# A change to a kernel

A Trainium2 kernel in raw Bass. Each change is traced through the code before it is run; then its result is given, and at the end why.

## The inputs

From the reference program:

~~~python
D_MODEL = 1024
BATCH = 1
SEQ = 1024
DEPTH = 1
DEC_BATCH = 1
DEC_SEQ = 64
PAST_LEN = 256
CHUNK = 64
D_MIX = D_MODEL
HEAD_DIM = 64
N_HEADS = (D_MIX // 2) // HEAD_DIM
N_KV_HEADS = 2
WINDOW = 128
N_PREV_CHUNKS = WINDOW // CHUNK
C_CONV = D_MIX - N_HEADS * HEAD_DIM
CONV_WIDTH = 31
N_GROUPS = 4
EXPERTS_PER_GROUP = 8
N_EXPERTS = N_GROUPS * EXPERTS_PER_GROUP
TOP_K = 2
D_EXPERT = D_MODEL // 2
PLE_DIM = 256
MOE_BLOCK = 128
EPS = 1e-6
Q_W = N_HEADS * HEAD_DIM
KV_W = N_KV_HEADS * HEAD_DIM
D_IN = Q_W + 2 * KV_W + 2 * C_CONV
IN_SPLITS = (Q_W, Q_W + KV_W, Q_W + 2 * KV_W, Q_W + 2 * KV_W + C_CONV)
kernel_name = 'hybrid_swa_conformer_hmoe_stream_step'
~~~

The reference program's inputs, by name, type and shape:

~~~text
x_prompt: float32 [1, 1024, 1024]
x_sample: float32 [1, 64, 1024]
p_prompt: float32 [1, 1, 1024, 256]
p_sample: float32 [1, 1, 64, 256]
cache_k: float32 [1, 1, 128, 2, 64]
cache_v: float32 [1, 1, 128, 2, 64]
state_conv: float32 [1, 1, 30, 512]
g_mix: float32 [1, 1024]
w_in: float32 [1, 1024, 1792]
g_q: float32 [1, 64]
g_k: float32 [1, 64]
sinks: float32 [1, 8]
w_dw: float32 [1, 31, 512]
b_dw: float32 [1, 512]
g_cn: float32 [1, 512]
b_cn: float32 [1, 512]
w_pw: float32 [1, 512, 512]
b_pw: float32 [1, 512]
g_oa: float32 [1, 512]
g_oc: float32 [1, 512]
w_out: float32 [1, 1024, 1024]
g_ffn: float32 [1, 1024]
w_coarse: float32 [1, 1024, 4]
b_coarse: float32 [1, 4]
w_fine: float32 [1, 4, 1024, 8]
b_fine: float32 [1, 4, 8]
w_e_gate: float32 [1, 32, 1024, 512]
w_e_up: float32 [1, 32, 1024, 512]
w_e_down: float32 [1, 32, 512, 1024]
g_ple: float32 [1, 1024]
w_ple_gate: float32 [1, 1024, 1024]
w_ple_proj: float32 [1, 256, 1024]
~~~

## The kernel

This version passes the check below. Parts that the changes do not touch are left out, as marked.

~~~python
from contextlib import ExitStack
import concourse.bass as bass
from concourse import mybir
ALU = mybir.AluOpType
ACT = mybir.ActivationFunctionType
AX = mybir.AxisListType
F32 = mybir.dt.float32
F32R = mybir.dt.float32r
BF16 = mybir.dt.bfloat16
I32 = mybir.dt.int32
P = 128
D = 1024
SEQ, SAMPLE = 1024, 64
TOKENS = SEQ + SAMPLE
NT = SEQ // P + 1
TS = NT - 1
KD = D // P
HD = 64
NH, NKV = 8, 2
QW, KVW = NH * HD, NKV * HD
C = 512
# ... lines 22 to 31 left out
PLE = 256
EPS = 1e-6
NEG = -1e30
CH = 2048
# ... lines 36 to 43 left out
def rows_of(t):
    return P if t < TS else SAMPLE
def build_step(nc, a, o):
    ctx = ExitStack()
    with ctx:
        def sem(name):
            return ctx.enter_context(nc.semaphore(name))
        CONST, B_SIZE = 1524, 8576
        RAW_MOE = 6 * CH
        mem = ctx.enter_context(nc.sbuf_tensor("mem", [P, CONST + NT * D + RAW_MOE + B_SIZE], F32))
# ... lines 54 to 56 left out
        ps = ctx.enter_context(nc.psum_tensor("ps", [P, 8, 512], F32))
# ... lines 58 to 62 left out
        def bank(b, n=512):
            return ps[:, b, 0:n]
        def banks2(b):
            return ps[:, b:b + 2, :].rearrange("p b n -> p (b n)")
        ident = take(P)
# ... lines 68 to 95 left out
        R = take(NT * D).rearrange("p (t n) -> p t n", t=NT)
# ... lines 97 to 101 left out
        S = take(4 * 2 * P)
        qT = take(NH * P)
        pT = take(D)
# ... lines 105 to 112 left out
        raw = [mem[:, A0 + CH * i:A0 + CH * (i + 1)] for i in range(6)]
        B0 = top[0] = A0 + RAW_MOE
        xb = [take(D) for _ in range(2)]
        gmix = take(D)
# ... lines 117 to 128 left out
        top[0] = B0 + 2 * D
        scr = take(2 * C)
        bpw, goc = take(C), take(C)
        gffn = take(D)
        hb = [take(D) for _ in range(2)]
        hT = take(D)
# ... lines 135 to 163 left out
        assert top[0] - NT * EPG >= B0 + 2 * D
        assert top[0] <= B0 + B_SIZE, top[0] - B0
        top[0] = B0
        xs = [take(D) for _ in range(2)]
        th = take(DE)
        y = take(D)
        graw = take(CH)
        wproj = take(CH)
        assert top[0] <= B0 + B_SIZE
        raw += [graw, wproj]
        top[0] = A0
        yb = [[take(D) for _ in range(2)] for _ in range(3)]
        xn3 = [take(D) for _ in range(2)]
        fin = [take(D) for _ in range(2)]
# ... lines 178 to 187 stand in the diff
        s_ld = sem("small_inputs_in")
        s_st = sem("conv_state_in")
# ... lines 190 to 201 left out
        s_xl = sem("x_lo")
        s_z = sem("projected")
# ... lines 204 to 227 left out
        s_zk = sem("last_glu_products")
        s_zero = sem("conv_pads_zero")
# ... lines 230 to 242 stand in the diff
        s_crs = sem("conv_rstd")
        s_cn = sem("conv_normed")
# ... lines 245 to 256 left out
        s_x1 = sem("mixer_residual")
# ... lines 258 to 262 left out
        s_hT = sem("hT_ready")
        s_rl = sem("router_products")
        s_lg = sem("router_logits")
# ... lines 266 to 269 left out
        s_mraw = [sem(f"expert_chunk_in_{c}") for c in range(6)] + [sem("spilled_down_in")] * 2
# ... lines 271 to 290 left out
        s_go = sem("pool_passed")
        g_idx, g_gath, g_use = sem("ovf_indices"), sem("ovf_gathered"), sem("ovf_chunk_used")
# ... lines 293 to 299 stand in the diff
        s_3r = sem("x2_rstd")
        s_3n = sem("x2_normed")
# ... lines 302 to 305 left out
        s_3th = sem("ple_tanh")
        s_3pt = sem("p_transposed")
        s_3pT = sem("pT3_ready")
        s_3p = sem("ple_proj_products")
        s_3m = sem("ple_gated")
# ... lines 311 to 323 left out
        PW0 = KD * GLU0
        glu, qkv_w = ([(w_in[:, 2 * i:2 * i + 2, GLU0:], 2 * i * D) for i in range(4)],
                      [(w_in[:, 2 * i:2 * i + 2, 0:GLU0], 2 * i * GLU0) for i in range(4)])
        mixer_chunks = glu + qkv_w[0:1] + [(w_pw, PW0)] + qkv_w[1:4] + [(w_out[:, 2 * i:2 * i + 2, :], 2 * i * D) for i in range(4)]
# ... lines 328 to 330 left out
        def chunk_buffer(j):
# ... lines 332 to 341 left out
            return raw1[i].rearrange("p (a n) -> p a n", n=D), s_raw[i], 1 if j < 2 else 6 + (j - 9) // 2
# ... lines 343 to 352 left out
        def mixer_hi(eng, j):
# ... lines 354 to 356 left out
            nc.scalar.activation(chunk_view(j, 0), buffer, ACT.Copy).then_inc(s_whi, 1)
        def lo_part(which, out, hi, full):
            return which.tensor_tensor(out, full, hi.bitcast(F32), ALU.subtract)
# ... lines 360 to 364 left out
        def split_product(out, act_hi, act_lo, w_at, first, last):
            nc.tensor.matmul(out, act_hi, whl[:, 0, w_at], start=first, stop=False)
            nc.tensor.matmul(out, act_hi, whl[:, 1, w_at], start=False, stop=False)
            return nc.tensor.matmul(out, act_lo, whl[:, 0, w_at], start=False, stop=last)
# ... lines 369 to 371 left out
            return a["x_prompt"][0, t * P:(t + 1) * P, :] if t < TS else a["x_sample"][0]
        def x_phase(t):
# ... lines 374 to 379 stand in the diff
            with eng.If(count > 2):
                with eng.Fori(1, NOVF - 1) as j:
                    with eng.If(count > j + 1):
                        block_of(j)
        gbuf = [graw, raw[4], raw[5]]
# ... lines 385 to 405 left out
        def _(sp):
            def load_x(n):
                t = n % NT
                if n >= 2:
                    if n < 20:
                        sp.wait_ge(s_xt, 2 * n - 2)
                    else:
                        sp.wait_ge(s_x1, n - 19)
                sp.dma_start(xb[n % 2][0:rows_of(t), :], x_phase(t) if n < NT else x_source(t)).then_inc(s_x[n % 2], 16)
# ... lines 415 to 443 left out
            for row, name in enumerate(("b_dw", "g_cn", "b_cn")):
                sp.dma_start(taps_in[TAPS + row:TAPS + row + 1, :], a[name]).then_inc(s_st, 16)
            sp.dma_start(vb[:, 3, :], a["cache_v"][0, 0].rearrange("t g d -> t (g d)")).then_inc(s_cv, 16)
            for n in range(2, 2 * NT):
# ... lines 448 to 475 left out
                if n == NT + 1:
# ... lines 477 to 483 left out
                    sp.dma_start(o["new_conv_sample"][0, 0], u2[SAMPLE - HALO:SAMPLE, :]).then_inc(s_uos, 16)
# ... lines 485 to 506 left out
            def expert_chunk(e, c):
                w = (gate_v, gate_v, up_v, up_v, down_v, down_v)[c]
                w = w[e] if isinstance(e, int) else w[bass.ds(e, 1)].rearrange("e a b -> (e a) b")
                w = w.rearrange("(p k) n -> p k n", p=P)
# ... lines 511 to 520 stand in the diff
                if t == 0:
                    for c in (0, 1):
                        sp.wait_ge(s_wlv, SPLIT_JOBS - c)
                        sp.dma_start(raw_view(c), expert_chunk(0, c)).then_inc(s_mraw[c], 16)
                sp.wait_ge(s_h, t + 1)
                sp.dma_start(H[t * P:(t + 1) * P], hb[t % 2]).then_inc(s_hst[t % 2], 16)
# ... lines 527 to 532 stand in the diff
            for c in range(4):
                load_expert_chunk(1, c, job(0, c) + 1)
# ... lines 535 to 543 left out
            for c in (4, 5):
                sp.dma_start(raw[c + 2].rearrange("p (k n) -> p k n", k=2), expert_chunk(spilled, c)).then_inc(s_mraw[c + 2], 16)
            w_gate = a["w_ple_gate"][0].rearrange("(k p) n -> p k n", p=P)
# ... lines 547 to 554 stand in the diff
                    sp.wait_ge(g_use, 6 * j + c + 1)
                    sp.dma_start(gbuf[c % 3].rearrange("p (k n) -> p k n", k=4 if c < 4 else 2), expert_chunk(e, c)).then_inc(g_raw[c % 3], 16)
            n_ovf = sp.value_load(novf[0:1, 0:1].bitcast(I32), min_val=0, max_val=NOVF)
# ... lines 558 to 581 stand in the diff
                    sp.wait_ge(s_3f, q + 1)
                    dst = o["y_prompt"][0, q * P:(q + 1) * P] if q < TS else o["y_sample"][0]
# ... lines 584 to 587 left out
        def _(pool):
            last_pow = []
            def rstd(dst, src, scale, signal, count, eps=EPS):
# ... lines 591 to 594 left out
                link(pool, "pool", nc.gpsimd.tensor_scalar(ms[:, 0:n], src, scale, eps, ALU.mult, ALU.add))
                nc.gpsimd.tensor_tensor(dst, ms[:, 0:n], neghalf[:, 0:n], ALU.pow).then_inc(signal, 1)
            link(pool, "pool", nc.gpsimd.memset(ident, 0.0))
            nc.gpsimd.affine_select(out=ident, in_=ident, compare_op=ALU.not_equal, fill=1.0, base=0,
# ... lines 599 to 602 left out
            def x_rstd(n):
                pool.wait_ge(s_ss, n + 1)
                if n < NT:
                    rstd(rsx[:, n:n + 1], ssx[:, n:n + 1], 4.0 / D, s_rs, n + 1, 4.0 * EPS)
                else:
                    rstd(rs2[:, n - NT:n - NT + 1], ss2[:, n - NT:n - NT + 1], 1.0 / D, s_rs, n + 1)
            def sample_taps(first, last):
# ... lines 610 to 618 left out
                if first < TAPS <= last:
                    pool.sem_inc(s_convs, 1)
            def conv_neg_mean(i):
                pool.wait_ge(s_cs, i + 1)
                at = slice(2 * i, min(2 * i + 2, NT))
                nc.gpsimd.tensor_scalar(nmean[:, at], nmean[:, at], -1.0 / C, None, ALU.mult).then_inc(s_cnm, 1)
            def conv_rstd(i):
                at = slice(2 * i, min(2 * i + 2, NT))
# ... lines 627 to 658 left out
            for t in range(NT):
                pool.wait_ge(s_hs, t + 1)
                pool.wait_ge(s_h, t)
                rstd(r1, ss1, 1.0 / D, s_hr, t + 1)
# ... lines 663 to 677 left out
            def gather(b, signal):
                nc.gpsimd.indirect_dma_start(out=xs[b], out_offset=None, in_=H,
                                             in_offset=bass.IndirectOffsetOnAxis(ap=idxg_cur[b].bitcast(I32), axis=0),
                                             bounds_check=TOKENS - 1, oob_is_err=False).then_inc(signal, 16)
            def scatter(b, signal):
                nc.gpsimd.indirect_dma_start(out=Y, out_offset=bass.IndirectOffsetOnAxis(ap=idxs_cur[b].bitcast(I32), axis=0),
                                             in_=y, in_offset=None, bounds_check=2 * TOKENS - 1,
# ... lines 685 to 748 left out
        def _(act):
            def square_sum(src, junk, out, signal):
                nc.scalar.activation(junk, src, ACT.Square, accum_out=out).then_inc(signal, 1)
# ... lines 752 to 759 left out
            def x_hi(n, half, b):
                act.wait_ge(s_xt, 2 * n + half + 1)
                nc.scalar.activation(ahl[:, n % 2, 0, half * C:(half + 1) * C], bank(b), ACT.Copy).then_inc(s_xh, 1)
# ... lines 763 to 770 left out
            for t in range(NT):
# ... lines 772 to 777 left out
                nc.scalar.activation(pT[:, 0:C], bank(3 + 2 * (t % 2)), ACT.Tanh).then_inc(s_th, 1)
                if t == 0:
                    act.wait_ge(s_stt, 1)
                    nc.scalar.activation(uT[:, :, 0:HALO], ps[:, 7, 0:KC * HALO].rearrange("p (c n) -> p c n", c=KC),
                                         ACT.Copy).then_inc(s_stt, 1)
                    nc.scalar.activation(kcache[0:HD, :], ps[0:HD, 7, KC * HALO:KC * HALO + NKV * P], ACT.Copy).then_inc(s_stt, 1)
                    nc.scalar.activation(convw.rearrange("p c j -> p (c j)"), ps[:, 7, TAPS_AT:TAPS_AT + KC * CROWS], ACT.Copy).then_inc(s_stt, 1)
                    nc.scalar.activation(lnh, ps[:, 7, TAPS_AT:TAPS_AT + KC * CROWS].rearrange("p (c j) -> p c j", c=KC)[:, :, TAPS + 1:CROWS],
                                         ACT.Copy, scale=0.5).then_inc(s_stt, 1)
            def phases_in_place(k):
                act.wait_ge(s_Ut, k + 1)
                nc.scalar.activation(U[:, 4 * k:4 * k + 4, BACK:BACK + P], bank(4 + k % 2).rearrange("p (g n) -> p g n", g=4),
                                     ACT.Copy).then_inc(s_U, 1)
# ... lines 791 to 795 left out
            nc.scalar.activation(uT[:, :, HALO:HALO + SAMPLE], bank(6).rearrange("p (c n) -> p c n", c=KC)[:, :, 0:SAMPLE],
                                 ACT.Copy).then_inc(s_uT, 1)
            for j in range(4, J_OUT):
                mixer_hi(act, j)
            def square_qk(t):
# ... lines 801 to 805 left out
                nc.scalar.activation(qkn[:, 0:QW + KVW], banks2(2)[:, 0:QW + KVW], ACT.Square).then_inc(s_sq, 1)
                nc.scalar.activation(vb[:, t % 3, :], banks2(2)[:, QW + KVW:GLU0], ACT.Copy).then_inc(s_v, 1)
            def exps(t, hf):
                act.wait_ge(s_nm, 2 * t + hf + 1)
                lo = P if t == 0 else 0
# ... lines 811 to 815 left out
            def pt_copy(t, hf):
                act.wait_ge(s_pt, 2 * t + hf + 1)
                lo = P if t == 0 else 0
                act_out = pT.rearrange("p (h k) -> p h k", h=4)[:, :, lo:2 * P]
                nc.scalar.activation(act_out, banks2(4).rearrange("p (h k) -> p h k", h=4)[:, :, lo:2 * P], ACT.Copy).then_inc(s_pT, 1)
# ... lines 821 to 826 left out
            def conv_tanh(u):
# ... lines 828 to 830 left out
                if u < 8:
                    c = u % 4
                    nc.scalar.activation(c_t[u % 4], bank(2 + u % 2), ACT.Tanh, bias=lnh[:, c, 1:2], scale=lnh[:, c, 0:1]).then_inc(s_cth, 1)
                else:
                    for c in range(KC):
                        at = slice(c * P, (c + 1) * P)
                        nc.scalar.activation(c_t[0][:, at], bank(0)[:, at], ACT.Tanh, bias=lnh[:, c, 1:2], scale=lnh[:, c, 0:1]).then_inc(s_cth, 1)
            def swish_hi(u):
                act.wait_ge(s_c2, u + 1)
                nc.scalar.activation(swish_at(u)[0], c_t[u % 4], ACT.Copy).then_inc(s_ch, 1)
            square_qk(0)
            for t in range(NT + 1):
# ... lines 843 to 846 left out
                if t < NT:
                    act.wait_ge(s_qkt, t + 1)
                    nc.scalar.activation(qT[0:HD, :], banks2(4)[0:HD, :], ACT.Copy).then_inc(s_qT, 1)
                    src = ps[0:HD, 6, 0:NKV * P].rearrange("p (g k) -> p g k", g=NKV)
                    nc.scalar.activation(kTb[0:HD, t % 2, :, P:2 * P], src, ACT.Copy).then_inc(s_kT, 1)
                    if t < TS - 1:
                        nc.scalar.activation(kTb[0:HD, (t + 1) % 2, :, 0:P], src, ACT.Copy).then_inc(s_kT, 1)
                    if t == TS - 1:
                        nc.scalar.activation(kTb[0:HD, (t + 1) % 2, :, 0:P], kcache[0:HD, :].rearrange("p (g k) -> p g k", g=NKV),
                                             ACT.Copy).then_inc(s_kT, 1)
# ... lines 857 to 873 left out
                if t == TS:
                    act.wait_ge(s_ut, 2)
                    nc.scalar.activation(R[0:SAMPLE, TS, C:2 * C], bank(0)[0:SAMPLE, :], ACT.Copy).then_inc(s_uT, 1)
# ... lines 877 to 883 left out
                if t >= 1:
                    act.wait_ge(s_oe, t)
                    act.wait_ge(s_ors, t - 1)
                    if t == 1:
                        act.wait_ge(s_uos, 16)
# ... lines 889 to 912 left out
            for t in range(NT + 2):
# ... lines 914 to 916 left out
                if t >= 2:
                    if t >= 3:
                        act.wait_ge(s_rl, t - 2)
                    for h in range(2):
                        act.wait_ge(s_ht, 2 * (t - 2) + h + 1)
                        nc.scalar.activation(hT[:, (1 - h) * C:(2 - h) * C], bank(7 - h), ACT.Copy).then_inc(s_hT, 1)
                if t < NT:
                    act.wait_ge(s_x1, t + 1)
# ... lines 925 to 934 stand in the diff
                    act.wait_ge(s_use, used)
                nc.scalar.activation(whl[:, 0, slot * CH:(slot + 1) * CH], raw[c], ACT.Copy).then_inc(s_mhi, jobs)
            def slots_hi(b, count):
                act.wait_ge(s_xst, count)
                nc.scalar.activation(ahl[:, b, 0, :], banks2(0), ACT.Copy).then_inc(s_xsh, 1)
            def gate_tanh(used, turned):
# ... lines 941 to 943 left out
                nc.scalar.activation(th, bank(2), ACT.Tanh, scale=0.5).then_inc(s_mth, 1)
            def hidden_hi(count):
                act.wait_ge(s_mht, count)
                nc.scalar.activation(hhl[:, 0, :], bank(4), ACT.Copy).then_inc(s_hh, 1)
            def out_left(b, used, scattered, indexed):
# ... lines 949 to 953 left out
                    act.wait_ge(s_idx, indexed)
                nc.scalar.activation(y[:, 0:C], bank(5), ACT.Copy, scale=w_cur[b]).then_inc(s_y0, 1)
# ... lines 956 to 961 stand in the diff
            act.wait_ge(s_idx0, 4)
            act.sem_inc(s_idx, 2)
# ... lines 964 to 975 left out
            for i, c in enumerate((4, 5)):
# ... lines 977 to 985 left out
            def ovf_block(j):
                act.wait_ge(g_pe, 2 * j + 1)
                nc.scalar.activation(xs[1], banks2(0), ACT.Copy).then_inc(g_act, 1)
                act.wait_ge(g_use, 6 * j + 5)
                nc.scalar.activation(th, bank(2), ACT.Tanh, scale=0.5).then_inc(g_act, 1)
                act.wait_ge(g_pe, 2 * j + 2)
                nc.scalar.activation(xs[0][:, 0:DE], bank(4), ACT.Copy).then_inc(g_act, 1)
# ... lines 993 to 995 left out
            def x2_square(t):
# ... lines 997 to 999 left out
                square_sum(R[:, t, :], junk_of(th, D), ssx[:, t:t + 1], s_3s)
            def x2_hi(t):
# ... lines 1002 to 1013 stand in the diff
            x2_square(2)
            for t in range(NT):
                if t >= 1:
# ... lines 1017 to 1030 stand in the diff
                link(dve, "dve", ins)
            def dve_chunk(j):
# ... lines 1033 to 1040 left out
            def x_lo(n, half, b):
                dve.wait_ge(s_xh, 2 * n + half + 1)
                at = slice(half * C, (half + 1) * C)
                lo_part(nc.vector, ahl[:, n % 2, 1, at], ahl[:, n % 2, 0, at], bank(b)).then_inc(s_xl, 1)
# ... lines 1045 to 1063 left out
            def conv_out(q):
# ... lines 1065 to 1069 left out
                for i in range(4):
                    g = slice(i * CG, (i + 1) * CG)
# ... lines 1072 to 1085 left out
            chain(nc.vector.tensor_reduce(same, ident.rearrange("p (s c) -> p c s", s=PH), AX.X, ALU.add))
# ... lines 1087 to 1113 left out
            def qk_norm(t):
# ... lines 1115 to 1117 left out
                nc.vector.tensor_tensor(qkn[:, 0:QW + KVW].rearrange("p (h d) -> p h d", d=HD),
                                        banks2(2)[:, 0:QW + KVW].rearrange("p (h d) -> p h d", d=HD),
# ... lines 1120 to 1122 left out
            def biased(t, hf):
                lo = P if t == 0 else 0
# ... lines 1125 to 1127 left out
                hs = slice(4 * hf, 4 * hf + 4)
                s = S.rearrange("p (h k) -> p h k", h=4)[:, :, lo:2 * P]
                nc.vector.scalar_tensor_tensor(s, banks2(6).rearrange("p (h k) -> p h k", h=4)[:, :, lo:2 * P],
                                               HD ** -0.5, bias[:, hs, lo:2 * P], ALU.mult, ALU.add).then_inc(s_sb, 1)
# ... lines 1132 to 1172 left out
            def swish_lo(u):
                dve.wait_ge(s_ch, u + 1)
                hi, lo = swish_at(u)
                lo_part(nc.vector, lo, hi, c_t[u % 4]).then_inc(s_cl, 1)
# ... lines 1177 to 1242 left out
            for t in range(NT + 2):
# ... lines 1244 to 1246 left out
                if t < NT:
                    dve.wait_ge(s_w, t + 1)
                    dve.wait_ge(s_x[t % 2], 16 * ((2 * NT + t) // 2 + 1))
                    nc.vector.tensor_tensor(R[:, t, :], banks2(2 + 2 * (t % 2)), xb[t % 2], ALU.add).then_inc(s_x1, 1)
                if t >= 2:
                    dve.wait_ge(s_rl, t - 1)
                    nc.vector.tensor_tensor(lg[:, t - 2, :], bank(6, NR), rbias, ALU.add).then_inc(s_lg, 1)
                if t < NT:
# ... lines 1255 to 1258 left out
                    dve.wait_ge(s_x1, t + 1)
# ... lines 1260 to 1272 left out
            dve.wait_ge(s_lg, NT)
# ... lines 1274 to 1365 left out
            chain(nc.vector.tensor_scalar(eb[:, 0:NBLK], ids, float(TOKENS), -float(TOKENS), ALU.is_gt, ALU.mult))
            chain(nc.vector.tensor_tensor(tmp48, tmp48, eb[:, 0:NBLK], ALU.add))
            nc.vector.tensor_copy(idx_gather.bitcast(I32), tmp48).then_inc(s_tab, 1)
            def expert_lo(J, slot, c, jobs=1):
                dve.wait_ge(s_mhi, J + 1)
                at = slice(slot * CH, (slot + 1) * CH)
                lo_part(nc.vector, whl[:, 1, at], whl[:, 0, at], raw[c]).then_inc(s_mlv, jobs)
            def slots_lo(b, count):
                dve.wait_ge(s_xsh, count)
                lo_part(nc.vector, ahl[:, b, 1, :], ahl[:, b, 0, :], banks2(0)).then_inc(s_xsl, 1)
# ... lines 1376 to 1422 left out
            def ovf_block(j):
# ... lines 1424 to 1431 left out
                nc.vector.tensor_scalar(y, banks2(5), w_cur[0], None, ALU.mult).then_inc(g_dve, 1)
# ... lines 1433 to 1445 left out
            def x2_lo(t):
                for h in range(2):
                    dve.wait_ge(s_3h, 2 * t + h + 1)
                    at = slice(h * C, (h + 1) * C)
# ... lines 1450 to 1457 stand in the diff
                nc.vector.scalar_tensor_tensor(fin[t % 2], tg[t % 2], 0.5, R[:, t, :], ALU.mult, ALU.add).then_inc(s_3f, 1)
            add_experts(0)
# ... lines 1460 to 1474 left out
        def _(pe):
            def strided_transposes(half, src, b, n):
                for i in range(4):
                    k = 4 * half + i
                    last = nc.tensor.transpose(ps[:, b, i * P:(i + 1) * P], src.rearrange("p (c k) -> p c k", k=n)[:, :, k], ident)
                return last
            def transposes(n, half, src, b, free=None):
                for i in range(4):
                    k = 4 * half + i
                    last = nc.tensor.transpose(ps[:, b, i * P:(i + 1) * P], src[:, k * P:(k + 1) * P], ident)
# ... lines 1485 to 1487 left out
            def x_transpose(n, half, b, src):
                pe.wait_ge(*x_normed(n))
                pe.wait_ge(s_xl, 2 * n + half if n > NT else max(0, 2 * n + half - 1))
                transposes(n, half, src, b).then_inc(s_xt, 1)
# ... lines 1492 to 1494 left out
            for t in range(NT):
# ... lines 1496 to 1504 left out
                for k in range(KD):
                    if t == 0 and k % 2 == 0:
                        weights_ready(pe, k // 2)
                    if k % 4 == 0:
                        pe.wait_ge(s_xl, 2 * t + k // 4 + 1)
                    hi, lo = act_tile(t % 2, k)
                    for n in range(2):
                        last = split_product(bank(zb + n), hi, lo, slice(k * D + n * C, k * D + (n + 1) * C), k == 0, k == KD - 1)
# ... lines 1513 to 1519 left out
                if t == 0:
                    pe.wait_ge(s_st, 16 * 7)
                    for c in range(KC):
                        nc.tensor.transpose(ps[:, 7, c * HALO:(c + 1) * HALO], S[0:HALO, c * P:(c + 1) * P], ident[0:HALO, 0:HALO])
                        nc.tensor.transpose(ps[:, 7, TAPS_AT + c * CROWS:TAPS_AT + (c + 1) * CROWS], taps_in[0:CROWS, c * P:(c + 1) * P],
                                            ident[0:CROWS, 0:CROWS])
                    for g in range(NKV):
                        last = nc.tensor.transpose(ps[0:HD, 7, KC * HALO + g * P:KC * HALO + (g + 1) * P], S[:, C + g * HD:C + (g + 1) * HD], ident)
                    last.then_inc(s_stt, 1)
            def turn_phases(k):
# ... lines 1530 to 1532 left out
                for i in range(4):
                    rows = u_all[:, 4 * k + i, :, :].rearrange("p s c -> p (s c)")
                    last = nc.tensor.transpose(ps[:, 4 + k % 2, i * P:(i + 1) * P], rows, ident)
# ... lines 1536 to 1558 left out
            def qkv(t, half):
# ... lines 1560 to 1566 left out
                pe.wait_ge(s_xl, 2 * n + half + 1)
                for k in range(4 * half, 4 * half + 4):
                    if t == 0 and k % 2 == 0:
                        weights_ready(pe, J_QKV[k // 2])
                    hi, lo = act_tile(n % 2, k)
# ... lines 1572 to 1575 left out
            def score(t, hf):
# ... lines 1577 to 1580 left out
                lo = P if t == 0 else 0
# ... lines 1582 to 1612 left out
            def turn_conv(u):
# ... lines 1614 to 1621 left out
                rows = slice(i * (P // 2), (i + 1) * (P // 2))
                for t in range(TS):
                    out = bank(b).rearrange("p (n s) -> p s n", s=PH)[:, PH - 1 - t, :]
                    last = nc.tensor.transpose(out, R[rows, t, C + c * P:C + (c + 1) * P], ident[rows, rows])
# ... lines 1626 to 1628 left out
            for t in range(NT + 1):
                if t + 1 < NT:
                    x_transpose(NT + t + 1, 0, 0, xb[(NT + t + 1) % 2])
                if t < NT:
# ... lines 1633 to 1639 left out
                    for h in range(NH):
                        nc.tensor.transpose(banks2(4)[0:HD, h * P:(h + 1) * P], qkn[:, h * HD:(h + 1) * HD], ident)
                    for g in range(NKV):
                        last = nc.tensor.transpose(ps[0:HD, 6, g * P:(g + 1) * P], qkn[:, QW + g * HD:QW + (g + 1) * HD], ident)
# ... lines 1644 to 1656 left out
                if t == TS:
                    pe.wait_ge(s_convs, 1)
                    pe.wait_ge(s_xl, 4 * NT)
                    for c in range(KC):
                        last = nc.tensor.transpose(ps[0:SAMPLE, 0, c * P:(c + 1) * P], acc[:, c, :], ident)
# ... lines 1662 to 1681 left out
            for t in range(NT):
# ... lines 1683 to 1685 left out
                for c in range(KC):
                    hi, lo = swish_tile(t, c)
                    last = split_product(bank(4 + t % 2), hi, lo, slice(PW0 + c * C, PW0 + (c + 1) * C), c == 0, c == KC - 1)
# ... lines 1689 to 1694 left out
            for t in range(NT + 2):
                n = 2 * NT + t + 1
                if t + 1 < NT:
                    pe.wait_ge(s_c4, t + 2)
                    for h in range(2):
                        pe.wait_ge(s_xl, 2 * n - 1 + h)
                        transposes(0, h, R[:, t + 1, :], h).then_inc(s_xt, 1)
                if t >= 2:
                    q = t - 2
                    pe.wait_ge(s_h, q + 1)
                    pe.wait_ge(s_hT, 2 * q)
                    transposes(0, 1, hb[q % 2], 7).then_inc(s_ht, 1)
                    pe.wait_ge(s_lg, q)
                    transposes(0, 0, hb[q % 2], 6).then_inc(s_ht, 1)
                if t < NT:
                    zb = 2 + 2 * (t % 2)
                    if t >= 2:
                        pe.wait_ge(s_x1, t - 1)
                    for k in range(KD):
                        if t == 0 and k % 2 == 0:
                            weights_ready(pe, J_OUT + k // 2)
                        if k % 4 == 0:
                            pe.wait_ge(s_xl, 2 * (n - 1) + k // 4 + 1)
                        hi, lo = act_tile((n - 1) % 2, k)
                        for i in range(2):
                            last = split_product(bank(zb + i), hi, lo, slice(k * D + i * C, k * D + (i + 1) * C), k == 0, k == KD - 1)
                    last.then_inc(s_w, 1)
                if t >= 2:
                    pe.wait_ge(s_hT, 2 * q + 2)
# ... lines 1724 to 1729 stand in the diff
            nc.tensor.matmul(bank(0, NE), tri16, A12[:, 0:NE], start=True, stop=True)
            nc.tensor.matmul(ps[:, 0, NE:(NT + 1) * NE], tri16, A12[:, NE:(NT + 1) * NE], start=True, stop=False)
            for t in range(NT - 1, -1, -1):
                later = A12[:, t * NE:(t + 1) * NE].unsqueeze(1).broadcast_to([P, NT - t, NE])
                last = nc.tensor.matmul(ps[:, 0, (t + 1) * NE:(NT + 1) * NE].rearrange("p (t n) -> p t n", n=NE), ones16, later,
# ... lines 1735 to 1740 stand in the diff
                                            start=(k == 0 and t == 0), stop=(k == 1 and t == NT - 1))
                last.then_inc(s_rtp, 1)
            def slots_turned(b, gathered, evacuated):
# ... lines 1744 to 1746 left out
                strided_transposes(0, xs[b], 0, KD)
                strided_transposes(1, xs[b], 1, KD).then_inc(s_xst, 1)
            def expert_product(J, slot, blocks, jobs=1):
                pe.wait_ge(s_mlv, J + 1)
                for i, (b, hi, lo, first, last) in enumerate(blocks):
                    ins = split_product(bank(b), hi, lo, slice(slot * CH + i * C, slot * CH + (i + 1) * C), first, last)
# ... lines 1753 to 1760 left out
            def down(J, slot):
                for c in (0, 1):
                    blocks = []
                    for i in range(4):
                        k = 2 * c + i // 2
                        at = slice(k * P, (k + 1) * P)
                        blocks.append((5 + i % 2, hhl[:, 0, at], hhl[:, 1, at], k == 0, k == KE - 1))
                    expert_product(J + c, slot(c), blocks)
            def hidden_turned(e):
# ... lines 1770 to 1776 stand in the diff
            slots_turned(1, 16, 1)
            up(0, 2, lambda c: 2 + c, 3)
# ... lines 1779 to 1797 left out
            def ovf_block(j):
                pe.wait_ge(g_gath, 16 * j + 16)
                strided_transposes(0, xs[0], 0, KD)
                strided_transposes(1, xs[0], 1, KD).then_inc(g_pe, 1)
                pe.wait_ge(g_act, 3 * j + 1)
                for c in range(4):
                    pe.wait_ge(g_raw[c % 3], 32 * j + 16 * (c // 3 + 1))
                    for i in range(4):
                        k = 4 * (c % 2) + i
                        last = nc.tensor.matmul(bank(2 + c // 2), xs[1][:, k * P:(k + 1) * P], gbuf[c % 3][:, i * C:(i + 1) * C],
                                                start=(k == 0), stop=(k == KD - 1))
# ... lines 1809 to 1817 left out
                                                start=(k == 0), stop=(k == KE - 1))
                    last.then_inc(g_use, 1)
# ... lines 1820 to 1869 stand in the diff
_OUTS = [('y_prompt', (1, SEQ, D)), ('y_sample', (1, SAMPLE, D)),
         ('new_k_prompt', (1, 1, P, NKV, HD)), ('new_v_prompt', (1, 1, P, NKV, HD)), ('new_conv_prompt', (1, 1, HALO, C)),
         ('new_k_sample', (1, 1, P, NKV, HD)), ('new_v_sample', (1, 1, P, NKV, HD)), ('new_conv_sample', (1, 1, HALO, C))]
def kernel(**inputs):
# ... lines 1874 to 1879 left out
    for name in _INS:
        arr = _np.ascontiguousarray(inputs[name])
        arrays[f"in_{name}"] = arr
        ins[name] = nc.dram_tensor(f"in_{name}", arr.shape, _mybir.dt.from_np(arr.dtype), kind="ExternalInput").ap()
    for name, shape in _OUTS:
        outs[name] = nc.dram_tensor(f"out_{name}", shape, F32, kind="ExternalOutput").ap()
# ... lines 1886 to 1888 left out
~~~

## The check

Each version is built for the chip and then run in the instruction-level simulator with its race detector on. The run must end, and the outputs must be finite and agree with the reference within bounds. A version can fail by a data race, a semaphore race, a deadlock, NaN or inf, wrong values, a read of memory that it has not written, or a refusal by the build. The simulator fills memory that was never written with NaN and refuses most reads of bytes that still belong to an earlier tile. The race detector takes semaphore waits and drains, with what follows from them, as order. Queue order serves between TensorE's matmuls and transposes, except in the row-tile case below; on another engine it does not order a compute instruction's write after an earlier compute instruction's read, whatever the distance. It also counts as data races, when nothing orders them, two engines on one PSUM bank and 32-partition quadrant, reads included; two matmuls from different row tiles of one tiling mode into one bank and quadrant; and two Pool instructions in which different Q7 cores both read or both write the same 16 partitions, the cores being counted from each operand's start partition. A wait on an engine's compute instruction covers its earlier compute instructions. Most reads of SBUF or PSUM bytes last written under another tensor's name are refused, padding included.

## Change 1, to the kernel above

~~~diff
--- before.py
+++ after.py
@@ -178,10 +178,14 @@
         assert top[0] <= A0 + RAW_MOE
         gple = xs[0]
         tg = [y, graw[:, 0:D]]
-        pT3 = [graw[:, D:D + PLE], graw[:, D + PLE:D + 2 * PLE]]
-        pin = [graw[:, D + 2 * PLE:D + 3 * PLE], graw[:, D + 3 * PLE:D + 4 * PLE]]
+        qb = [wproj[:, i * D:(i + 1) * D] for i in range(2)]
+        w_ple = raw[4]
+        pin = [raw[5][:, i * PLE:(i + 1) * PLE] for i in range(2)]
+        pT3 = [raw[5][:, (2 + i) * PLE:(3 + i) * PLE] for i in range(2)]
+        q_out = raw[5][:, 4 * PLE:4 * PLE + D]
         TD = nc.dram_tensor("taps_by_channel", (C, TAPS), F32).ap()
         H = nc.dram_tensor("h_rows", (TOKENS, D), F32).ap()
+        Q = nc.dram_tensor("ple_rows", (TOKENS, D), F32).ap()
         Y = nc.dram_tensor("y_rows", (2 * TOKENS, D), F32).ap()
         s_id = sem("identity_made")
         s_const = sem("constants_made")
@@ -230,13 +234,13 @@
         s_tapin = sem("taps_out_then_in_place")
         s_ut = sem("sample_glu_then_conv_transposed")
         s_uT = sem("sample_glu_then_conv_in_place")
-        s_uos = sem("sample_conv_state_out")
+        s_uos = sem("sample_conv_state_then_ple_rows_out")
         s_Ut = sem("glu_turned")
         s_U = sem("glu_phases_in_place")
         s_wc = sem("conv_weights_made")
         s_cm = sem("conv_products")
         s_ce = sem("conv_rows")
-        s_convs = sem("sample_conv_done")
+        s_convs = sem("sample_conv_then_ple_row_halves_done")
         s_cs = sem("conv_sums")
         s_cnm = sem("conv_neg_means")
         s_cq = sem("conv_squares")
@@ -293,7 +297,7 @@
         g_raw = [sem(f"ovf_chunk_in_{i}") for i in range(3)]
         g_pe, g_act, g_dve, g_scat = sem("ovf_pe"), sem("ovf_act"), sem("ovf_vector"), sem("ovf_scattered")
         s_y = [sem(f"y_in_{i}") for i in range(3)]
-        s_p = [sem("p_in_0"), sem("p_in_1")]
+        s_p = [sem("p_then_ple_rows_in_0"), sem("p_then_ple_rows_in_1")]
         s_gp = sem("w_ple_proj_in")
         s_x2 = sem("moe_residual")
         s_3s = sem("x2_sum_squares")
@@ -374,6 +378,10 @@
             if t == TS:
                 return a["x_sample"][0]
             return a["x_prompt"][0].rearrange("(p s) d -> s p d", s=PH)[PH - 1 - t]
+        def project_banks(t):
+            return (4, 5) if t % 2 == 0 else (1, 3)
+        def ple_rows_in(t):
+            return 16 * ((5 if t % 2 == 0 else 4) + t // 2 + 1)
         def extra_blocks(eng, count, block_of):
             with eng.If(count > 1):
                 block_of(0)
@@ -511,10 +519,18 @@
                 return w[:, 4 * (c % 2):4 * (c % 2) + 4, :] if c < 4 else w[:, 2 * (c % 2):2 * (c % 2) + 2, :]
             def raw_view(c):
                 return raw[c].rearrange("p (k n) -> p k n", k=4 if c < 4 else 2)
+            def load_p(t):
+                if t >= 2:
+                    sp.wait_ge(s_3pt, t - 1)
+                src = a["p_prompt"][0, 0, t * P:(t + 1) * P] if t < TS else a["p_sample"][0, 0]
+                sp.dma_start(pin[t % 2][0:rows_of(t)], src).then_inc(s_p[t % 2], 16)
             sp.wait_ge(s_cl, 9)
             sp.wait_ge(s_pw, 1)
-            for c in (2, 3, 4, 5):
+            for c in (2, 3):
                 sp.dma_start(raw_view(c), expert_chunk(0, c)).then_inc(s_mraw[c], 16)
+            sp.dma_start(w_ple.rearrange("p (k n) -> p k n", k=2), a["w_ple_proj"][0].rearrange("(k p) n -> p k n", p=P)).then_inc(s_gp, 16)
+            load_p(0)
+            load_p(1)
             for n in range(2 * NT + 2, 3 * NT):
                 load_x(n)
                 t = n - 2 * NT - 2
@@ -527,6 +543,16 @@
             for t in (NT - 2, NT - 1):
                 sp.wait_ge(s_h, t + 1)
                 sp.dma_start(H[t * P:t * P + rows_of(t)], hb[t % 2][0:rows_of(t)]).then_inc(s_hst[t % 2], 16)
+            for t in range(NT):
+                if t + 2 < NT:
+                    load_p(t + 2)
+                r = rows_of(t)
+                sp.wait_ge(s_convs, 1 + 2 * t + 2)
+                sp.dma_start(Q[t * P:t * P + r], q_out[0:r]).then_inc(s_uos, 16)
+            sp.wait_ge(s_3p, NT)
+            sp.dma_start(raw_view(4), expert_chunk(0, 4)).then_inc(s_mraw[4], 16)
+            sp.wait_ge(s_uos, 16 + 16 * NT)
+            sp.dma_start(raw_view(5), expert_chunk(0, 5)).then_inc(s_mraw[5], 16)
             def load_expert_chunk(e, c, lo_before):
                 sp.wait_ge(s_mlv, lo_before)
                 sp.dma_start(raw_view(c), expert_chunk(e, c)).then_inc(s_mraw[c], 16)
@@ -547,8 +573,14 @@
             for c in range(4):
                 sp.wait_ge(s_mlv, job(NE, c) + 1)
                 sp.dma_start(raw[c].rearrange("p (k n) -> p k n", k=2), w_gate[:, 2 * c:2 * c + 2, :]).then_inc(s_mraw[c], 16)
+            def load_projected(t):
+                r = rows_of(t)
+                if t >= 2:
+                    sp.wait_ge(s_3m, t - 1)
+                sp.dma_start(qb[t % 2][0:r], Q[t * P:t * P + r]).then_inc(s_p[t % 2], 16)
             sp.wait_ge(s_mlv, J_PLE)
-            sp.dma_start(wproj.rearrange("p (k n) -> p k n", k=2), a["w_ple_proj"][0].rearrange("(k p) n -> p k n", p=P)).then_inc(s_gp, 16)
+            load_projected(0)
+            load_projected(1)
             def ovf_block(j):
                 e = sp.value_load((ebk[0:1, j + 1:j + 2] if isinstance(j, int) else ebk[0:1, bass.ds(j + 1, 1)]).bitcast(I32), min_val=0, max_val=NE - 1)
                 for c in range(6):
@@ -558,24 +590,17 @@
             extra_blocks(sp, n_ovf, ovf_block)
             sp.wait_ge(s_moe, 1)
             sp.wait_ge(s_mlv, J_PLE + 4)
-            def load_p(t):
-                if t >= 2:
-                    sp.wait_ge(s_3pt, t - 1)
-                src = a["p_prompt"][0, 0, t * P:(t + 1) * P] if t < TS else a["p_sample"][0, 0]
-                sp.dma_start(pin[t % 2][0:rows_of(t)], src).then_inc(s_p[t % 2], 16)
             for t in range(NT + 3):
                 if t < NT:
                     r = rows_of(t)
                     if t >= 3:
                         sp.wait_ge(s_x2, t - 2)
-                    if t == 0:
-                        load_p(0)
                     for k in range(2):
                         sp.dma_start(yb[t % 3][k][0:r], Y[k * TOKENS + t * P:k * TOKENS + t * P + r]).then_inc(s_y[t % 3], 16)
                     if t == 0:
                         sp.dma_start(gple, a["g_ple"][0].partition_broadcast(P)).then_inc(s_gm, 16)
-                    else:
-                        load_p(t)
+                if 3 <= t <= NT:
+                    load_projected(t - 1)
                 if t >= 3:
                     q = t - 3
                     r = rows_of(q)
@@ -925,10 +950,23 @@
                     if t >= 1:
                         act.wait_ge(s_hr, t)
                     square_sum(R[:, t, :], junk_of(scr[:, P:2 * C], D), ss1, s_hs)
+            def p_turned(t):
+                act.wait_ge(s_3pt, t + 1)
+                nc.scalar.activation(pT3[t % 2], bank(7 - t % 2, PLE), ACT.Copy).then_inc(s_3pT, 1)
+            def projected(t):
+                act.wait_ge(s_3p, t + 1)
+                act.wait_ge(s_uos, 16 + 16 * t)
+                for i, b in enumerate(project_banks(t)):
+                    nc.scalar.activation(q_out[:, i * C:(i + 1) * C], bank(b), ACT.Copy).then_inc(s_convs, 1)
             act.wait_ge(s_rta, 1)
             nc.scalar.activation(eqc, dc, ACT.Exp).then_inc(s_rta, 1)
+            p_turned(0)
+            p_turned(1)
+            projected(0)
             act.wait_ge(s_rta, 3)
             nc.scalar.activation(e2, mt, ACT.Exp).then_inc(s_rta, 1)
+            p_turned(2)
+            projected(1)
             def expert_hi(J, slot, c, arrived, used, jobs=1):
                 act.wait_ge(s_mraw[c], arrived)
                 if used is not None:
@@ -956,6 +994,12 @@
             act.wait_ge(s_w, NT)
             for c in range(4):
                 expert_hi(c, c, c, 16, None, 3 if c == 3 else 1)
+                p_turned(c + 3)
+                projected(c + 2)
+            for t in (6, 7, 8):
+                if t + 1 < NT:
+                    p_turned(t + 1)
+                projected(t)
             slots_hi(0, 1)
             slots_hi(1, 2)
             gate_tanh(2, None)
@@ -1002,12 +1046,6 @@
                 for h in range(2):
                     act.wait_ge(s_3t, 2 * t + h + 1)
                     nc.scalar.activation(ahl[:, t % 2, 0, h * C:(h + 1) * C], bank(h), ACT.Copy).then_inc(s_3h, 1)
-                if t >= 1:
-                    p_turned(t)
-            def p_turned(t):
-                act.wait_ge(s_3pt, t + 1)
-                nc.scalar.activation(pT3[t % 2], bank(6, PLE), ACT.Copy).then_inc(s_3pT, 1)
-            p_turned(0)
             x2_square(0)
             x2_hi(0)
             x2_square(1)
@@ -1017,14 +1055,14 @@
                     act.wait_ge(s_3g, t)
                     if t >= 3:
                         act.wait_ge(s_3f, t - 2)
-                    nc.scalar.activation(tg[(t - 1) % 2], banks2(2), ACT.Tanh, scale=0.5).then_inc(s_3th, 1)
+                    nc.scalar.activation(tg[(t - 1) % 2], banks2(2 + 2 * ((t - 1) % 2)), ACT.Tanh, scale=0.5).then_inc(s_3th, 1)
                 if t + 1 < NT:
                     x2_hi(t + 1)
                 if t + 3 < NT:
                     x2_square(t + 3)
             act.wait_ge(s_3g, NT)
             act.wait_ge(s_3f, NT - 2)
-            nc.scalar.activation(tg[(NT - 1) % 2], banks2(2), ACT.Tanh, scale=0.5).then_inc(s_3th, 1)
+            nc.scalar.activation(tg[(NT - 1) % 2], banks2(2 + 2 * ((NT - 1) % 2)), ACT.Tanh, scale=0.5).then_inc(s_3th, 1)
         @block.vector
         def _(dve):
             def chain(ins):
@@ -1450,8 +1488,8 @@
                     lo_part(nc.vector, ahl[:, t % 2, 1, at], ahl[:, t % 2, 0, at], bank(h)).then_inc(s_3l, 1)
             def add_ple(t):
                 dve.wait_ge(s_3th, t + 1)
-                dve.wait_ge(s_3p, t + 1)
-                nc.vector.scalar_tensor_tensor(tg[t % 2], tg[t % 2], 1.0, banks2(4), ALU.add, ALU.mult).then_inc(s_3m, 1)
+                dve.wait_ge(s_p[t % 2], ple_rows_in(t))
+                nc.vector.scalar_tensor_tensor(tg[t % 2], tg[t % 2], 1.0, qb[t % 2], ALU.add, ALU.mult).then_inc(s_3m, 1)
                 dve.wait_ge(s_3m, t + 1)
                 if t >= 2:
                     dve.wait_ge(s_out[t % 2], 16 * (t // 2))
@@ -1724,6 +1762,32 @@
                     for k in range(KD):
                         last = nc.tensor.matmul(bank(6, NR), hT[:, k * P:(k + 1) * P], wr[:, k, :], start=(k == 0), stop=(k == KD - 1))
                     last.then_inc(s_rl, 1)
+            def p_transpose(t):
+                pe.wait_ge(s_p[t % 2], 16 * (t // 2 + 1))
+                pe.wait_ge(s_3pT, max(0, t - 1))
+                for k in range(PLE // P):
+                    last = nc.tensor.transpose(ps[:, 7 - t % 2, k * P:(k + 1) * P], pin[t % 2][:, k * P:(k + 1) * P], ident)
+                last.then_inc(s_3pt, 1)
+            def ple_project(t):
+                if t == 0:
+                    pe.wait_ge(s_gp, 16)
+                pe.wait_ge(s_3pT, t + 1)
+                if t >= 2:
+                    pe.wait_ge(s_convs, 1 + 2 * (t - 1))
+                for k in range(PLE // P):
+                    for i, b in enumerate(project_banks(t)):
+                        last = nc.tensor.matmul(bank(b), pT3[t % 2][:, k * P:(k + 1) * P], w_ple[:, k * D + i * C:k * D + (i + 1) * C],
+                                                start=(k == 0), stop=(k == PLE // P - 1))
+                last.then_inc(s_3p, 1)
+            pe.wait_ge(s_hT, 2 * NT)
+            pe.wait_ge(s_lg, NT)
+            pe.wait_ge(s_x1, NT)
+            pe.wait_ge(s_xl, 6 * NT)
+            p_transpose(0)
+            p_transpose(1)
+            for t in range(2):
+                ple_project(t)
+                p_transpose(t + 2)
             pe.wait_ge(s_ld, 16 * LOADS)
             pe.wait_ge(s_rt, 1)
             pe.wait_ge(s_const, 6)
@@ -1735,6 +1799,9 @@
                                         start=False, stop=(t == 0), skip_group_check=(t > 0))
             last.then_inc(s_rtp, 1)
             for k in range(2):
+                for t in range(2, 6) if k == 0 else range(6, 7):
+                    ple_project(t)
+                    p_transpose(t + 2)
                 pe.wait_ge(s_rt, 2 + k)
                 for t in range(NT):
                     last = nc.tensor.matmul(bank(2, 2 * NBLK), Ph[:, t * P:(t + 1) * P], V[:, t * 2 * NBLK:(t + 1) * 2 * NBLK],
@@ -1770,7 +1837,10 @@
                 pe.wait_ge(s_mh, e + 1)
                 pe.wait_ge(s_hl, e + 1)
                 strided_transposes(0, th, 4, KE).then_inc(s_mht, 1)
+            for t in range(7, NT):
+                ple_project(t)
             pe.wait_ge(s_tab, 1)
+            pe.wait_ge(s_convs, 1 + 2 * (NT - 1))
             slots_turned(0, 16, None)
             pe.wait_ge(s_xsl, 1)
             gate(0, 0, lambda c: c)
@@ -1820,50 +1890,30 @@
             n_ovf = pe.value_load(novf[0:1, 0:1].bitcast(I32), min_val=0, max_val=NOVF)
             pe.sem_inc(g_use, 3)
             extra_blocks(pe, n_ovf, ovf_block)
-            def p_transpose(t):
-                pe.wait_ge(s_p[t % 2], 16 * (t // 2 + 1))
-                pe.wait_ge(s_3pT, t)
-                for k in range(PLE // P):
-                    last = nc.tensor.transpose(ps[:, 6, k * P:(k + 1) * P], pin[t % 2][:, k * P:(k + 1) * P], ident)
-                last.then_inc(s_3pt, 1)
             def x2_transpose(t):
                 pe.wait_ge(s_3n, t + 1)
                 for h in range(2):
                     if t >= 1:
                         pe.wait_ge(s_3l, 2 * t + h - 1)
                     transposes(0, h, xn3[t % 2], h).then_inc(s_3t, 1)
-            def ple_project(t):
-                pe.wait_ge(s_3pT, t + 1)
-                pe.wait_ge(s_3m, t)
-                for k in range(PLE // P):
-                    for i in range(2):
-                        last = nc.tensor.matmul(bank(4 + i), pT3[t % 2][:, k * P:(k + 1) * P], wproj[:, k * D + i * C:k * D + (i + 1) * C],
-                                                start=(k == 0), stop=(k == PLE // P - 1))
-                last.then_inc(s_3p, 1)
             pe.wait_ge(s_moe, 1)
-            pe.wait_ge(s_gp, 16)
-            p_transpose(0)
-            ple_project(0)
             x2_transpose(0)
             for t in range(NT):
                 if 1 <= t < NT - 1:
                     x2_transpose(t + 1)
-                    p_transpose(t + 1)
-                pe.wait_ge(s_3th, t)
+                if t >= 2:
+                    pe.wait_ge(s_3th, t - 1)
                 for k in range(KD):
                     if t == 0 and k == KD // 2:
                         x2_transpose(1)
-                        p_transpose(1)
                     if t == 0 and k % 2 == 0:
                         pe.wait_ge(s_mlv, J_PLE + k // 2 + 1)
                     if k % 4 == 0:
                         pe.wait_ge(s_3l, 2 * t + k // 4 + 1)
                     hi, lo = act_tile(t % 2, k)
                     for i in range(2):
-                        last = split_product(bank(2 + i), hi, lo, slice(k * D + i * C, k * D + (i + 1) * C), k == 0, k == KD - 1)
+                        last = split_product(bank(2 + 2 * (t % 2) + i), hi, lo, slice(k * D + i * C, k * D + (i + 1) * C), k == 0, k == KD - 1)
                 last.then_inc(s_3g, 1)
-                if t >= 1:
-                    ple_project(t)
 _INS = ['x_prompt', 'x_sample', 'p_prompt', 'p_sample', 'cache_k', 'cache_v', 'state_conv', 'g_mix', 'w_in', 'g_q', 'g_k',
         'sinks', 'w_dw', 'b_dw', 'g_cn', 'b_cn', 'w_pw', 'b_pw', 'g_oa', 'g_oc', 'w_out', 'g_ffn', 'w_coarse', 'b_coarse',
         'w_fine', 'b_fine', 'w_e_gate', 'w_e_up', 'w_e_down', 'g_ple', 'w_ple_gate', 'w_ple_proj']
~~~

### Trace

1. Hunks in order.
- Aliases: `qb` = wproj halves, `w_ple` = raw[4], `pin`/`pT3`/`q_out` = raw[5] at 0:512, 512:1024, 1024:2048; DRAM `Q`.
- `s_uos`, `s_convs`, `s_p` gain later counts.
- Helpers: banks (4,5) or (1,3); row-load counts.
- SP: raw[4]/raw[5] first take w_ple_proj and p; expert chunks 4 and 5 load later; a Q store loop is added.
- SP tail: Q rows load into `qb`; `load_p` leaves.
- ACT: `p_turned` and `projected` move among the router exps and expert 0's hi jobs; tanh alternates banks 2,3 and 4,5.
- DVE: `add_ple` reads `qb`, waiting on `s_p`.
- PE: transposes and projections move to the router phase, banks 7/6 and 4,5/1,3; the final gate products alternate banks.

2. Space and names. raw[5] holds 2048 words: 2·256 + 2·256 + 1024 = 2048, exact. w_ple is 2·1024 = 2048. `qb` fills wproj exactly. All are slices of the one F32 `mem`, so no other tensor's name is involved. `raw += [graw, wproj]` precedes the aliases. Operand dtypes stay F32; no GpSimd or DMA operand is in PSUM.

3. Are raw[4] and raw[5] free that early? The old code loaded chunks 4 and 5 there after the same `s_cl` 9 and `s_pw` 1 waits, which remain. ACT writes pT3 and q_out without those waits itself, but `p_turned` waits `s_3pt`, PE incremented it after waiting `s_p`, and SP issued that load after the waits. Closed by that chain.

4. Are PSUM banks free at the first `p_transpose`? PE waits `s_hT` 18 (ACT's reads of banks 7 and 6), `s_lg` 9 (DVE's bank 6), `s_x1` 9 (DVE's banks 2 to 5), and `s_xl` 54. The last mixer product already waits 2·26+1+1 = 54, so 54 is reachable and covers banks 0 and 1. Router products use bank 0 (320 columns) and bank 2; projections use 1, 3, 4, 5. The bank 2 group stays open across `ple_project(6)`, but that writes 4 and 5, so `first_mm` clears nothing of bank 2; the Trainium skill's PSUM page limits the clear to the output's own bank.

5. Transpose buffers. t=2: `s_3pT` ≥ 1, so bank 7 has been copied out. t=8: `s_3pT` ≥ 7, so tile 6 is copied. Can ACT overwrite pT3[0] for t=2 while project(0) reads? `p_turned(2)` waits `s_3pt` 3, and transpose(2) is issued after project(0); TensorE matmuls complete in program order per the Trainium skill's tensor engine page. Closed. PE's sequence is project 0,1 with transposes 2,3; project 2..5 with 4..7; project 6 with 8; then 7,8. Every tile occurs once.

6. Projection banks and q_out. After `projected(t)`, `s_convs` = 1+2(t+1). `ple_project(2)` waits 3: projected(0) done. project(8) waits 15: projected(6) done. The Q store t waits 2t+3, both halves written. `projected(t)` waits `s_uos` 16+16t: the conv state store plus t Q stores. The next store is not issued before this wait passes, so two stores never share the count in flight. Can pool's increment of `s_convs` race with ACT's? PE waited `s_convs` 1 before the conv transpose, and ACT waited `s_ut` 2 after it. Ordered.

7. p loads. s_p[0] gets tiles 0,2,4,6,8, total 80; s_p[1] gets 1,3,5,7, total 64. load_p(4) waits `s_3pt` 3, so tile 2 was read, which itself required s_p[0] ≥ 32. Tile 8 fills 64 rows; the rest holds tile 6, finite, and only 64 rows of q_out are stored.

8. Cycle in the new interleaving? ACT after `s_rta` 1: p_turned 0,1, projected(0). PE supplies transposes 0,1 and project(0) first. PE transpose(3) needs load_p(3), which SP issues after Q store 0, needing `s_convs` 3 from projected(0), before ACT's `s_rta` 3 wait. So PE reaches the rank products without ACT's second exp. project(2) then needs p_turned(2), behind `s_rta` 3. Does DVE give that third count only after the last `s_rtp`? The DVE lines are left out. `e2` is the exp of `mt`, and nothing printed makes it depend on the rank products. This stays a residual doubt.

9. Middle trip: project(4) needs `s_3pT` 5, from ACT after expert_hi(1), and `s_convs` 7 from projected(2). transpose(6) needs load_p(6), issued after Q store 3 (`s_convs` 9 = projected(3), which needs project(3)). Earlier everywhere. Last: project(6) needs p_turned(6), after expert_hi(3), whose raw[3] was loaded early and whose `used` is None. transpose(8) needs load_p(8), after store 5 (`s_convs` 13, projected(5)). p_turned(8) follows projected(6), and PE needs neither beyond that to reach transpose(8). project(8) waits 15, given by projected(6). No loop.

10. Handoff to the experts. `slots_turned(0)` writes banks 0,1 after `s_convs` 17, which is projected(7), last reader of 1 and 3. projected(8) still reads 4,5. Could hidden_turned(0) hit bank 4? It waits `s_mh`, which rests on ACT's gate tanh, later on ACT than projected(8); a wait on a compute instruction covers its engine's earlier compute instructions. Closed. Chunk 4 reloads after `s_3p` 9 and chunk 5 after `s_uos` 160 = 16+16·9, with pin and pT3 readers covered by `s_3p` 9. `s_mraw` still reaches 16 there, and ACT needs chunks 4,5 only after gate_tanh.

11. Q rows back. SP itself waited `s_uos` 160, so Q has landed. `qb` overwrites wproj after the unchanged `s_mlv` J_PLE wait; overflow uses graw, raw[4], raw[5], not wproj. ple_rows_in(0)=96=80+16, (1)=80=64+16, (7)=128, (8)=160=80+5·16. load_projected(2) waits `s_3m` 1, add_ple(0) finished with qb[0]; calls run t=3..9 for tiles 2..8. Cycle? At SP t=3 the yb load precedes the `s_3m` wait, so ACT's x2_square(3), ahead of tanh(0), is fed. The store in the same trip already waited `s_3f` 1, which implies `s_3m` 1. Closed.

12. Final gates. t=0 writes 2,3; t=1 writes 4,5 after `s_moe`, as ple_project(0) did with 4,5. t=2 waits `s_3th` 1, tanh(0) done; t=8 waits 7, tanh(6) done. ACT reads the matching pair. ahl[0] for tile 2 is rewritten only after transpose(2), which follows gate(0) on PE. The removed `s_3p` wait guarded banks 4,5 that DVE no longer reads. Values: q is the same product, copied in fp32, and the (tanh+1)·q form is unchanged.

13. Forecast. Every bank, buffer and count closes on printed lines. The riskiest new access is ACT's write of q_out against the Q store's read, closed by `act.wait_ge(s_uos, 16 + 16 * t)`. The remaining doubt is the unseen place of the third `s_rta` count. A pass is expected.

Verdict before the run: it passes the check (chance of passing: 85 in 100).

### Result

The version passed the check. It also gave the right result on a Trainium2 chip.

## Why change 1 passed

A near version failed with a data race:

~~~text
PsumBankConflict: PSUM bank conflict (core 0): PE WRITE(ps) and the earlier Activation READ(ps) both use PSUM bank 1, partitions 0-31, and nothing orders them: the earlier instruction is Activation instruction #365 and engine PE is only synchronized with Activation instructions through #364.
Prior Instruction I-2013 : ACT Activation wait:S[sample_conv_state_then_ple_rows_out]>=128 out=[dt.float32@mem_set+22004:[[31604, 128], [1, 512]]] in=[dt.float32@ps_set+512:[[4096, 128], [1, 512]], 0, 1, 0] func=ActivationFunctionType.Copy  update:S[sample_conv_then_ple_row_halves_done]++1
[cut]
~~~

From that version to this one:

~~~diff
--- before.py
+++ after.py
@@ -1841,4 +1841,5 @@
                 ple_project(t)
             pe.wait_ge(s_tab, 1)
+            pe.wait_ge(s_convs, 1 + 2 * (NT - 1))
             slots_turned(0, 16, None)
             pe.wait_ge(s_xsl, 1)
~~~

The weak spot is the handoff of PSUM bank 1. `projected(7)` reads `project_banks(7)`, banks 1 and 3, and `slots_turned(0, 16, None)` then transposes into banks 0 and 1. Nothing else orders that PE write after ACT's read. In `ple_project(8)` PE waits only for `s_convs` 1+2·7 = 15, the end of `projected(6)`, and for `s_3pT` 9, given by `p_turned(8)`, the instruction just before `projected(7)` on ACT. `s_tab` brings no later ACT read.

The added `pe.wait_ge(s_convs, 1 + 2 * (NT - 1))` waits for 17: one from Pool and two from each of tiles 0 to 7, so both halves of `projected(7)` are done.

The near version lacks only this line. Its message names ACT #365, with `>=128` = 16+16·7 and input `ps_set+512`, which is bank 1: the first copy of `projected(7)`. PE is synchronized through #364, which fits `p_turned(8)`. The PE write is likely the second `strided_transposes`, into bank 1.

The deciding rule is in the message and in the Trainium skill's PSUM page: two engines on one bank and quadrant must be ordered, reads included. That page also reports a hardware error and wrong reads for such overlap. A chip run of the near version: not run.

The trace in hindsight. Step 10 decided it: it names "`s_convs` 17, which is projected(7), last reader of 1 and 3", before `slots_turned(0)` writes banks 0 and 1. Two steps have false words. Step 11: "The store in the same trip already waited `s_3f` 1". `load_projected(t - 1)` stands before that wait; at t=3 SP waits for `s_x2` 1 and then `s_3m` 1, both before `s_3f` 1; `s_3m` 1 is reachable because tile 0's rows were already loaded and tile 3's yb load precedes the `s_3m` wait. Step 13: "Every bank, buffer and count closes on printed lines". The increments of `s_mh` (step 10) and the third of `s_rta` (step 8) are left out. The pass settles step 8's doubt: no deadlock arises there. Step 13 ranks `q_out` as riskiest; the near version broke at bank 1.

To carry over. When extra work on borrowed PSUM banks is placed before an existing phase, find that phase's first write to each bank and check that its engine waits for the last evacuation, since a bank-reuse wait inside the new loop covers only the tile two before.
